# A change to a kernel

A Trainium2 kernel in raw Bass. Each change is traced through the code before it is run; then its result is given, and at the end why.

## The inputs

From the reference program:

~~~python
D_MODEL = 1024
BATCH = 1
SEQ = 512
DEPTH = 2
N_EVEN = (DEPTH + 1) // 2
N_ODD = DEPTH // 2
NORM_EPS = 1e-6
D_FF = 4 * D_MODEL
LRU_WIDTH = D_MODEL // 2
LRU_BLOCKS = 8
LRU_BLOCK = LRU_WIDTH // LRU_BLOCKS
CONV_WIDTH = 4
LRU_C = 8.0
RWKV_WIDTH = D_MODEL // 2
RWKV_HEAD = 64
RWKV_HEADS = RWKV_WIDTH // RWKV_HEAD
DECAY_LORA = 64
AAA_LORA = 64
GATE_LORA = 128
RWKV_LN_EPS = 64e-5
RWKV_COLS = 3 * RWKV_WIDTH + DECAY_LORA + AAA_LORA + GATE_LORA
AB_IN = 2 * LRU_WIDTH + RWKV_COLS
RET_HEADS = 4
RET_QK = D_MODEL
RET_V = 2 * D_MODEL
RET_DK = RET_QK // RET_HEADS
RET_DV = RET_V // RET_HEADS
RET_CHUNK = 128
RET_EPS = 1e-6
ROPE_BASE = 10000.0
RET_IN = 2 * RET_QK + 2 * RET_V
kernel_name = "hybrid_rglru_rwkv7_retention_trunk"
~~~

The reference program's inputs, by name, type and shape:

~~~text
x: float32 [1, 512, 1024]
norm_mix_pre: float32 [2, 1024]
norm_mix_post: float32 [2, 1024]
norm_ffn_pre: float32 [2, 1024]
norm_ffn_post: float32 [2, 1024]
ffn_w_in: float32 [2, 1024, 4096]
ffn_w_out: float32 [2, 4096, 1024]
ab_w_in: float32 [1, 1024, 2816]
ab_w_out: float32 [1, 1024, 1024]
lru_conv_w: float32 [1, 4, 512]
lru_conv_b: float32 [1, 512]
lru_wa: float32 [1, 8, 64, 64]
lru_ba: float32 [1, 512]
lru_wx: float32 [1, 8, 64, 64]
lru_bx: float32 [1, 512]
lru_lambda: float32 [1, 512]
rwkv_mu: float32 [1, 1792]
rwkv_w0: float32 [1, 512]
rwkv_w2: float32 [1, 64, 512]
rwkv_a0: float32 [1, 512]
rwkv_a2: float32 [1, 64, 512]
rwkv_g2: float32 [1, 128, 512]
rwkv_k_k: float32 [1, 512]
rwkv_k_a: float32 [1, 512]
rwkv_r_k: float32 [1, 512]
rwkv_ln_w: float32 [1, 512]
rwkv_ln_b: float32 [1, 512]
ret_w_in: float32 [1, 1024, 6144]
ret_w_out: float32 [1, 2048, 1024]
~~~

## The kernel

This version passes the check below. Parts that the changes do not touch are left out, as marked.

~~~python
from contextlib import ExitStack
import numpy as np
import concourse.bass as bass
from concourse import mybir
F32 = mybir.dt.float32
F32R = mybir.dt.float32r
ALU = mybir.AluOpType
ACT = mybir.ActivationFunctionType
P = 128
D = 1024
T = 512
KT = D // P
TT = T // P
FF = 4 * D
EPS = 1e-6
C = 64
NCH = T // C
# ... lines 18 to 23 left out
CHUNK = 2048
# ... lines 25 to 47 left out
K_EYE, K_EYE2, K_HEAD1, K_HEADS = 0, 128, 192, 194
K_D16T, K_D16, K_O, K_LT, K_LE = (322 + 64 * i for i in range(5))
K_RESET = 322 + 64 * 5
NCONST = K_RESET + T
R_COS, R_SIN, R_DECAY = 0, T, 2 * T
NRET = 2 * T + RET_HEADS * T
SERIES = {
    "low_rank_products": "lin_w lin_a lin_g",
# ... lines 56 to 70 stand in the diff
    "head_outputs": "yc ln_inv yn y_affine y_bonus yb_ready",
}
SERIES_OF = {name: (group, k, len(names.split())) for group, names in SERIES.items()
             for k, name in enumerate(names.split())}
def constants():
    c = np.zeros((P, NCONST), np.float32)
    row, col = np.arange(P)[:, None] % C, np.arange(C)[None, :]
    c[:, K_EYE:K_EYE + P] = np.eye(P)
    c[:, K_EYE2:K_EYE2 + C] = row == col
    head = np.arange(P) // C
    c[:, K_HEAD1:K_HEAD1 + 2] = head[:, None] == np.arange(2)[None, :]
    c[:, K_HEADS:K_HEADS + P] = head[:, None] == head[None, :]
    for at, r, k in ((K_D16T, col, row), (K_D16, row, col)):
        c[:, at:at + C] = (r > k) & (r // 16 == k // 16)
    c[:, K_O:K_O + C] = (row > col) & (row // 16 != col // 16)
    c[:, K_LT:K_LT + C] = row < col
    c[:, K_LE:K_LE + C] = row <= col
    c[:, K_RESET:] = np.arange(T)[None, :] % C != 0
# ... lines 89 to 98 left out
class Count:
# ... lines 100 to 104 left out
    def now(self, b):
        return self.n[b]
def trunk_kernel(nc, x, weights, pairs, vectors, const, ret_const, last_gain, out):
    with ExitStack() as ctx:
        def sb(name, cols, dt=F32):
            return ctx.enter_context(nc.sbuf_tensor(name, [P] + (cols if isinstance(cols, list) else [cols]), dt))
        sems = {}
        def S(name):
            name = SERIES_OF.get(name, (name,))[0]
            if name not in sems:
                sems[name] = ctx.enter_context(nc.semaphore(name))
            return sems[name]
        def nth(name, n):
            if name not in SERIES_OF:
                return S(name), n
            _, place, size = SERIES_OF[name]
            return S(name), (n - 1) * size + place + 1
# ... lines 122 to 125 left out
        XH = sb("XH", [KT, T], F32R)
        XL = sb("XL", [KT, T], F32R)
# ... lines 128 to 130 left out
        for i in range(RING):
            at = ring + i * 8 * CHUNK
            raw.append(nc.alloc_sbuf_tensor_at(f"raw{i}", [P, CHUNK], F32, offset=at))
            WL.append(nc.alloc_sbuf_tensor_at(f"WL{i}", [P, CHUNK], F32R, offset=at))
            WH.append(nc.alloc_sbuf_tensor_at(f"WH{i}", [P, CHUNK], F32R, offset=at + 4 * CHUNK))
        cst = sb("cst", NCONST)
# ... lines 137 to 146 left out
        class Place:
            def __init__(self, at=start):
                self.at = at
            def __call__(self, name, cols, dt=F32):
                cols = cols if isinstance(cols, list) else [cols]
                t = nc.alloc_sbuf_tensor_at(name, [P] + cols, dt, offset=self.at)
                self.at += (int(np.prod(cols)) * 4 + 31) // 32 * 32
                assert self.at <= start + ARENA, (name, self.at - start)
                return t
        norm = Place()
        sq, sums, hn = norm("sq", [KT, T]), norm("sums", [2, T]), norm("hn", [2, T])
# ... lines 158 to 167 stand in the diff
        BDa, BDx = ab("BDa", P), ab("BDx", P)
        kkm, kkroot, kkinv, lnroot, lninv, PC = (ab(n, 8) for n in
                                                 ("kkm", "kkroot", "kkinv", "lnroot", "lninv", "PC"))
        ffn = Place(NORM)
        AH, AL = ffn("AH", [KT, T], F32R), ffn("AL", [KT, T], F32R)
        relu, squared = ffn("relu", [2, T]), ffn("squared", [2, T])
        hT, gain_row = ffn("hT", [TT, D]), ffn("gain_row", D)
        uT = nc.alloc_sbuf_tensor_at("uT", [P, TT, D], F32, offset=start)
# ... lines 176 to 179 left out
        for i in range(2):
            at = re.at
            over = Place(at)
            qH, kH = over(f"qH{i}", [2, T], F32R), over(f"kH{i}", [2, T], F32R)
            qL, kL = over(f"qL{i}", [2, T], F32R), over(f"kL{i}", [2, T], F32R)
            over = Place(at + 16 * T)
# ... lines 186 to 190 left out
            yv.append(nc.alloc_sbuf_tensor_at(f"yv{i}", [P, 4, T], F32, offset=re.at))
            BL.append(re(f"BL{i}", [4, T], F32R))
        VH = re("VH", [TT, T], F32R)
        VL = nc.alloc_sbuf_tensor_at("VL", [P, TT, T], F32R, offset=start + 16 * T)
        SC_AT, NSC = [0, 512, 896, 1152], 1280
        SH = re("SH", NSC, F32R)
        Sc = nc.alloc_sbuf_tensor_at("Sc", [P, NSC], F32, offset=re.at)
# ... lines 198 to 204 stand in the diff
        head1 = cst[:, K_HEAD1:K_HEAD1 + 2]
        ones1 = vec[:, NVEC - 1:NVEC]
        X = [(XH[:, kt, :], XL[:, kt, :]) for kt in range(KT)]
        A = [(AH[:, kt, :], AL[:, kt, :]) for kt in range(KT)]
        B = [[(BH[i][:, k, :], BL[i][:, k, :]) for k in range(4)] for i in range(2)]
        def chunked(t):
            return t[:].rearrange("p (c t) -> p c t", t=C)
        def table(k):
            return cst[:, k:k + C][:, None, :].to_broadcast([P, NCH, C])
# ... lines 214 to 220 left out
        def first_half_hi(act, c):
            act.wait_ge(S(f"half_loaded{c}"), 16)
            nc.scalar.activation(WH[c][:, :CHUNK // 2], raw[c][:, :CHUNK // 2], ACT.Copy).then_inc(S("half_hi"), 1)
        def second_half_hi(act, c):
            act.wait_ge(S(f"raw_loaded{c}"), 16)
            nc.scalar.activation(WH[c][:, CHUNK // 2:], raw[c][:, CHUNK // 2:], ACT.Copy).then_inc(S("w_hi"), 1)
# ... lines 227 to 234 left out
        def split_hi(act, c):
            if c < ALL_CHUNKS:
                i, n = c % RING, size(c)
                act.wait_ge(S(f"raw_loaded{i}"), c // RING * 16 + 16)
                nc.scalar.activation(WH[i][:, :n], raw[i][:, :n], ACT.Copy).then_inc(S("w_hi"), 1)
        def split_lo(dve, c):
            if c < ALL_CHUNKS:
                i, n = c % RING, size(c)
                dve.wait_ge(S("w_hi"), c + 1)
                nc.vector.tensor_tensor(WL[i][:, :n], raw[i][:, :n], WH[i][:, :n], ALU.subtract).then_inc(S("w_lo"), 1)
# ... lines 245 to 249 left out
        def columns(c, j, rows=KT, width=2 * P):
            return [wtile(c, k, j * P, width) for k in range(rows)]
        def units(pe, use, banks, ws, xs, left=0, tile_ready=None, part=None):
# ... lines 253 to 256 left out
            for k, (xh, xl) in enumerate(xs):
# ... lines 258 to 261 left out
                for b, w in zip(banks, ws):
                    wh, wl = w[k]
                    first = k == (part[0] if part else 0) and b == banks[0]
                    mm = pe.matmul(bank[b][:], wh, xh, start=(k == 0), stop=False)
                    if first and left > 0:
                        mm.then_inc(S("chunk_left"), 1)
                    mm = pe.matmul(bank[b][:], wh, xl, start=False, stop=False)
                    if first and left > 1:
                        mm.then_inc(S("chunk_left"), 1)
                    mm = pe.matmul(bank[b][:], wl, xh, start=False, stop=(k == len(xs) - 1))
                    if k == len(xs) - 1:
                        mm.then_inc(S(f"acc_full{b}"), 1)
        def token_sums(pe, b, src, first, last):
            for t in range(TT):
                mm = pe.matmul(bank[b][:, t:t + 1], src[:, t * P:(t + 1) * P], ones1, start=(first and t == 0),
                               stop=(last and t == TT - 1), skip_group_check=True)
            return mm
        def spread(pe, b, src):
            for t in range(TT):
                mm = pe.transpose(bank[b][:, t * P:(t + 1) * P], src[:, t:t + 1].to_broadcast([P, P]), eye)
# ... lines 282 to 402 left out
        def turn_h_pe(pe, t):
            for kt in range(KT):
                mm = pe.transpose(bank[4 + 2 * (t % 2) + kt // 4][:, kt % 4 * P:(kt % 4 + 1) * P],
# ... lines 406 to 412 left out
        def out_by_token_pe(pe, use, c, done):
            for n, banks in enumerate(TOKEN_BANKS):
# ... lines 415 to 418 left out
                for half in range(2):
                    cj = c + 4 + 2 * n + half
                    chunk_ready(pe, cj)
                    for t, b in enumerate(banks):
                        tok = slice(t * P, (t + 1) * P)
                        for k in range(4):
# ... lines 425 to 428 left out
                            mm = pe.matmul(bank[b][:], AH[:, kt, tok], wh, start=(kt == 0), stop=False)
# ... lines 430 to 432 left out
                            mm = pe.matmul(bank[b][:], AL[:, kt, tok], wh, start=False, stop=(kt == KT - 1))
# ... lines 434 to 491 left out
        def ffn_pe(pe, use, c0, m, layer):
            for q in range(QUARTERS):
# ... lines 494 to 497 left out
                for j in range(0, 8 if layer else 16, 2):
                    cj = c + j // 2
                    if q == 0 and j == 0:
                        chunk_ready(pe, cj + 1)
                        ws = [columns(cj + k // 2, k % 2) for k in range(4)]
                        ready = x_tiles(pe, m)
# ... lines 504 to 512 left out
                    for k in range(2):
                        left = 0 if k else 2 if q == 0 and j == 4 else 1
# ... lines 515 to 550 left out
        def ffn_dve(dve, use, c0, m, layer):
            dve.wait_ge(S("rb_ready"), m + 1)
            for q in range(QUARTERS):
                done = 8 * QUARTERS * layer + 8 * q
                for j in range(8 if layer else 16):
# ... lines 556 to 574 left out
                    if j % 2 == 0 and (q or j):
                        split_lo(dve, c0 + 8 * q + j // 2 + 2)
                if layer:
                    out_by_token_dve(dve, use, c0 + 8 * q, q)
        UNITS = {"k": (0, 1), "r": (0, 0), "v": (1, 0), "ax": (1, 1), "ag": (2, 0)}
        ROWS = (slice(0, C), slice(C, P))
# ... lines 581 to 584 left out
        def in_unit(pe, use, name, pair, part=(0, KT)):
            k, half = UNITS[name]
# ... lines 587 to 590 left out
            units(pe, use, [in_bank(name, pair)], [columns(c, half, KT, P if name == "ag" else 2 * P)], X,
                  1 if new and part[0] == 0 and (name != "k" or pair == 0) else 0, part=part)
        def in_evac(dve, use, name, pair):
            b = in_bank(name, pair)
            n = use.next(b)
            dve.wait_ge(S(f"acc_full{b}"), n)
            if pair:
                dve.wait_ge(*nth({"r": "r_mixed", "k": "k_mixed", "v": "v_mixed", "ax": "lru_in",
                                  "ag": "ya_ready"}[name], pair))
# ... lines 600 to 614 stand in the diff
                               start=(t == 0), stop=(t == TT - 1), skip_group_check=True)
            mm.then_inc(S(signal), 1)
        def head_spread(pe, b, src, signal):
            for t in range(TT):
                for j, rows in enumerate(ROWS):
                    mm = pe.matmul(bank[b][rows, t * P:(t + 1) * P],
                                   src[:, 2 * t + j:2 * t + j + 1].to_broadcast([P, C]), eye,
                                   start=True, stop=True)
            mm.then_inc(S(signal), 1)
        LAST = PAIRS - 1
        def out_bank(m, pair):
            return (2, 5, 6, 7, 1, 0, 4, 3)[m] if pair == LAST else (1, 0, 3, 4)[m % 4] if pair == LAST - 1 else (m + 1) % 2
        def y_tile(pe, pair):
            def ready(k):
                pe.wait_ge(S("yb_lo" if k else "ya_lo"), pair + 1)
            return ready
        def out_units(pe, use, pair, ms=range(KT)):
# ... lines 632 to 636 left out
            ys = [(yH[y][:, k, :], yL[y][:, k, :]) for k in range(2)]
            if pair == LAST:
                units(pe, use, [out_bank(m, pair) for m in range(4)], ws[:4], ys, 1, y_tile(pe, pair))
            for m in ms:
                if pair < LAST or m >= 4:
                    units(pe, use, [out_bank(m, pair)], [ws[m]], ys, 1 if m == 0 and pair < LAST - 1 else 0,
                          y_tile(pe, pair) if m == 0 else None)
        def front_pe(pe, use, p):
            def need(*names):
                for name in names:
                    pe.wait_ge(*nth(name, p + 1))
            def was(*names):
                for name in names:
                    pe.wait_ge(*nth(name, p))
            def low_ranks():
                w = pp[p % 2]
                pe.wait_ge(S(f"pp_loaded{p % 2}"), 16 * (p // 2) + 16)
                pe.matmul(bank[3][:], w[0:C, P_W2A2:P_W2A2 + P], lora[0:C, :], start=True, stop=True).then_inc(S("lin_w"), 1)
                pe.matmul(bank[4][:], w[C:P, P_W2A2:P_W2A2 + P], lora[C:P, :], start=True, stop=True).then_inc(S("lin_a"), 1)
            if p == PAIRS:
                out_units(pe, use, LAST - 1, (0,))
                was("ys")
                pe.matmul(bank[5][:], heads, Zt[:], start=True, stop=True).then_inc(S("y_sum"), 1)
# ... lines 660 to 676 left out
            else:
                low_ranks()
                was("ys")
                pe.matmul(bank[5][:], heads, Zt[:], start=True, stop=True).then_inc(S("y_sum"), 1)
                in_unit(pe, use, "k", p, (0, 3))
                was("yc_sq")
                head_sums(pe, 6, ARK, "y_var")
# ... lines 684 to 693 left out
            head_spread(pe, 5, kkinv, "kk_spread")
# ... lines 695 to 703 left out
            pe.wait_ge(S("gate_blocks"), 4 * p + 4)
            pe.matmul(bank[3][:], BDa[:], lax[:], start=True, stop=True).then_inc(S("gate_r"), 1)
            pe.matmul(bank[4][:], BDx[:], lax[:], start=True, stop=True).then_inc(S("gate_i"), 1)
            in_unit(pe, use, "ag", p)
            if 0 < p < LAST:
                out_units(pe, use, p - 1)
        def chunks_pe(pe, use, p):
# ... lines 711 to 789 stand in the diff
                for name in names:
                    act.wait_ge(*nth(name, p + 1))
            def was(*names):
                for name in names:
                    act.wait_ge(*nth(name, p))
            def evac(name, dst, b, ready, func=ACT.Copy, **kw):
                need(name)
# ... lines 797 to 803 stand in the diff
                evac("lin_a", W[4], 4, "iclr", ACT.Sigmoid, bias=pv(Q_A0, p))
            if p:
                was("yc")
                nc.scalar.activation(ARK[:], Vt[:], ACT.Square).then_inc(S("yc_sq"), 1)
                was("y_var")
                nc.scalar.activation(lnroot[:], bank[6][:, 0:8], ACT.Sqrt, bias=epsc[:, 1:2],
                                     scale=1.0 / C).then_inc(S("ln_root"), 1)
# ... lines 811 to 826 left out
            if p:
                was("yb_ready")
                nc.scalar.activation(yH[(p - 1) % 2][:, 1, :], Zt[:], ACT.Copy).then_inc(S("yb_hi"), 1)
            if p < PAIRS:
# ... lines 831 to 833 left out
                evac("lin_g", gout, 2, "g_out")
                evac("gate_r", ARB, 3, "lru_r", ACT.Sigmoid, bias=pv(Q_BA, p))
                evac("gate_i", Bt, 4, "lru_i", ACT.Sigmoid, bias=pv(Q_BX, p))
                need("lru_r")
                nc.scalar.activation(Kt[:], ARB[:], ACT.Tanh, scale=sp[:, 10, p:p + 1]).then_inc(S("lru_tanh"), 1)
                need("lru_tanh")
                nc.scalar.activation(ARB[:], ARB[:], ACT.Exp, scale=sp[:, 11, p:p + 1]).then_inc(S("lru_a"), 1)
                nc.scalar.activation(Kt[:], Kt[:], ACT.Sqrt).then_inc(S("lru_root"), 1)
                need("lru_scale")
                nc.scalar.activation(Uag[:], Uag[:], ACT.Gelu_apprx_tanh).then_inc(S("gelu"), 1)
                if p in FILLED:
                    ya_high(act, p)
                    split_hi(act, 4 * p + 4)
        FILLED = range(1, LAST)
        def ya_high(act, p):
            act.wait_ge(*nth("ya_ready", p + 1))
            nc.scalar.activation(yH[p % 2][:, 0, :], Bt[:], ACT.Copy).then_inc(S("ya_hi"), 1)
        def chunks_act(act, use, p):
# ... lines 852 to 877 stand in the diff
            U, dst, k = MIXES[name]
            mu = V_MIX + k * PAIRS + p
            nc.vector.tensor_tensor(mixdiff[:], U[:, 0:T], U[:, 1:T + 1], ALU.subtract).then_inc(S(name + "_diff"), 1)
            dve.wait_ge(S(name + "_diff"), p + 1)
            nc.vector.scalar_tensor_tensor(dst[:], mixdiff[:], vec[:, mu:mu + 1], U[:, 1:T + 1], ALU.mult,
                                           ALU.add).then_inc(S(name + "_mixed"), 1)
        def front_dve(dve, use, p):
            def need(*names):
                for name in names:
                    dve.wait_ge(*nth(name, p + 1))
            def was(*names):
                for name in names:
                    dve.wait_ge(*nth(name, p))
            def conv():
                nc.vector.tensor_scalar(lax[:], Uax[:, 0:T], pv(Q_CW, p), pv(Q_CB, p), ALU.mult, ALU.add).then_inc(S("conv"), 1)
                for k in range(1, 4):
                    dve.wait_ge(S("conv"), 3 * p + k)
                    nc.vector.scalar_tensor_tensor(lax[:], Uax[:, k:k + T], pv(Q_CW + k, p), lax[:], ALU.mult,
                                                   ALU.add).then_inc(S("lru_in" if k == 3 else "conv"), 1)
            def normalized():
                was("ln_spread", "yc")
                nc.vector.tensor_tensor(O[:], Vt[:], bank[7][:], ALU.mult).then_inc(S("yn"), 1)
                was("yn")
                nc.vector.tensor_scalar(O[:], O[:], pv(Q_LNW, p - 1), pv(Q_LNB, p - 1), ALU.mult,
                                        ALU.add).then_inc(S("y_affine"), 1)
                was("y_affine", "bonus")
                nc.vector.tensor_tensor(O[:], O[:], bonus[:], ALU.add).then_inc(S("y_bonus"), 1)
                was("y_bonus", "g_out")
                nc.vector.tensor_tensor(Zt[:], O[:], gout[:], ALU.mult).then_inc(S("yb_ready"), 1)
# ... lines 907 to 910 left out
            def head_centred():
                was("ys", "y_sum")
                nc.vector.scalar_tensor_tensor(Vt[:], bank[5][:], -1.0 / C, Zt[:], ALU.mult,
                                               ALU.add).then_inc(S("yc"), 1)
# ... lines 915 to 938 left out
            nc.vector.tensor_tensor_scan(W[5][:], cst[:, K_RESET:K_RESET + T], W[3][:], 0.0, ALU.mult,
                                         ALU.add).then_inc(S("cumlog"), 1)
# ... lines 941 to 943 left out
            nc.vector.tensor_scalar(X2[:], W[4][:], -1.0, pv(Q_KA, p), ALU.add, ALU.mult).then_inc(S("k_factor"), 1)
# ... lines 945 to 947 left out
                shift_mix(dve, p, "k")
                normalized()
            need("kk_sum")
            nc.vector.tensor_scalar(kkm[:], bank[6][:, 0:8], 1e-24, None, ALU.max).then_inc(S("kk_floor"), 1)
            need("k_factor", "k_mixed")
            nc.vector.scalar_tensor_tensor(X2[:], X2[:], 1.0, W[1][:], ALU.add, ALU.mult).then_inc(S("k_new"), 1)
            need("k_new", "dec_inv", "kk_sum")
# ... lines 955 to 960 stand in the diff
            need("dec", "r_mixed")
            nc.vector.tensor_tensor(Rd[:], W[0][:], W[8][:], ALU.mult).then_inc(S("rd_ready"), 1)
            need("cumlog_before")
            nc.vector.scalar_tensor_tensor(W[3][:], W[0][:], pv(Q_RK, p), X2[:], ALU.mult,
                                           ALU.mult).then_inc(S("rk_ready"), 1)
            nc.vector.tensor_copy(PC[:], chunked(W[8])[:, :, C - 1]).then_inc(S("pc_ready"), 1)
            need("kk_spread")
# ... lines 968 to 970 left out
            nc.vector.scalar_tensor_tensor(W[5][:], W[11][:], -1.0, W[10][:], ALU.mult,
                                           ALU.mult).then_inc(S("z_ready"), 1)
            nc.vector.tensor_tensor(mixdiff[:], W[11][:], W[4][:], ALU.mult).then_inc(S("b_plain"), 1)
            need("b_plain")
            nc.vector.tensor_tensor(W[6][:], mixdiff[:], W[9][:], ALU.mult).then_inc(S("b_ready"), 1)
# ... lines 976 to 980 left out
            for dst, k in ((BDa, P_WA), (BDx, P_WX)):
                for j, rows in enumerate(ROWS):
                    nc.vector.tensor_copy(dst[rows, j * C:(j + 1) * C],
                                          pp[p % 2][rows, k:k + C]).then_inc(S("gate_blocks"), 1)
            in_evac(dve, use, "ax", p)
            conv()
            split_lo(dve, 4 * p + 3)
# ... lines 988 to 991 left out
            nc.vector.tensor_tensor(bonus[:], W[2][:], bank[7][:], ALU.mult).then_inc(S("bonus"), 1)
            need("lru_i", "lru_in")
            nc.vector.tensor_tensor(Bt[:], Bt[:], lax[:], ALU.mult).then_inc(S("lru_iu"), 1)
            in_evac(dve, use, "ag", p)
            need("lru_a", "lru_root")
            nc.vector.scalar_tensor_tensor(Kt[:], ARB[:], 1.0, Kt[:], ALU.add, ALU.mult).then_inc(S("lru_scale"), 1)
            if p in FILLED:
# ... lines 999 to 1007 left out
        def lru_drive(dve, p):
            dve.wait_ge(*nth("lru_scale", p + 1))
            dve.wait_ge(*nth("lru_iu", p + 1))
            nc.vector.tensor_tensor(Kt[:], Kt[:], Bt[:], ALU.mult).then_inc(S("lru_drive"), 1)
        def lru_scan(dve, p):
            dve.wait_ge(*nth("lru_drive", p + 1))
            nc.vector.tensor_tensor_scan(Bt[:], ARB[:], Kt[:], 0.0, ALU.mult, ALU.add).then_inc(S("lru_h"), 1)
        def ya_out(dve, p):
            dve.wait_ge(*nth("lru_h", p + 1))
            dve.wait_ge(*nth("gelu", p + 1))
            nc.vector.tensor_tensor(Bt[:], Bt[:], Uag[:], ALU.mult).then_inc(S("ya_ready"), 1)
        def ya_low(dve, p):
            dve.wait_ge(*nth("ya_hi", p + 1))
            nc.vector.tensor_tensor(yL[p % 2][:, 0, :], Bt[:], yH[p % 2][:, 0, :], ALU.subtract).then_inc(S("ya_lo"), 1)
        def chunks_dve(dve, use, p):
# ... lines 1023 to 1082 stand in the diff
                pool.dma_start(pp[(p + 1) % 2][:], pairs[p + 1]).then_inc(S(f"pp_loaded{(p + 1) % 2}"), 16)
        def mixers_ab(eng, use, front, chunks):
            for p in range(PAIRS):
                front(eng, use, p)
                chunks(eng, use, p)
            front(eng, use, PAIRS)
        def last_out_pe(pe, use):
# ... lines 1090 to 1095 left out
        def last_out_dve(dve, use):
# ... lines 1097 to 1100 left out
            split_lo(dve, FFN0_CHUNK + 1)
# ... lines 1102 to 1111 left out
        def ret_pe(pe, use, m):
            for hd in range(RET_HEADS):
# ... lines 1114 to 1117 left out
                cols = [columns(c, 0), columns(c, 1), columns(c + 1, 0), columns(c + 1, 1)]
                if hd == 0:
                    chunk_ready(pe, c + 1)
                    ready = x_tiles(pe, m)
# ... lines 1122 to 1127 left out
                else:
# ... lines 1129 to 1135 left out
                    for b in (2, 3, 4, 5):
                        pe.wait_ge(S(f"acc_free{b}"), use.now(b))
                for half in range(2):
                    cv = c + 2 + half
                    chunk_ready(pe, cv)
                    for k in range(4):
                        kt = half * 4 + k
                        wh, wl = (w[cv % RING][:, k * T:(k + 1) * T] for w in (WH, WL))
                        for t in range(TT):
                            tok = slice(t * P, (t + 1) * P)
                            mm = pe.matmul(bank[2 + t][:], XH[:, kt, tok], wh, start=(kt == 0), stop=False)
                            if k == 0 and t == 0:
                                mm.then_inc(S("chunk_left"), 1)
                            mm = pe.matmul(bank[2 + t][:], XH[:, kt, tok], wl, start=False, stop=False)
                            if k == 0 and t == 0 and half == 0 and hd == 0:
                                mm.then_inc(S("chunk_left"), 1)
                            mm = pe.matmul(bank[2 + t][:], XL[:, kt, tok], wh, start=False, stop=(kt == KT - 1))
# ... lines 1153 to 1163 left out
                for J in range(TT):
                    tok, n = slice(J * P, (J + 1) * P), T - J * P
                    for k in range(2):
                        pe.matmul(bank[2 + J][:, 0:n], kH[:, k, tok], qH[:, k, J * P:], start=(k == 0), stop=False)
                        pe.matmul(bank[2 + J][:, 0:n], kH[:, k, tok], qL[:, k, J * P:], start=False, stop=False)
                        mm = pe.matmul(bank[2 + J][:, 0:n], kL[:, k, tok], qH[:, k, J * P:], start=False, stop=(k == 1))
                    mm.then_inc(S("scores"), 1)
                gate(1)
                for E in range(4):
                    dv = slice(E * P, (E + 1) * P)
                    for J in range(TT):
                        to, at = bank[2 + E][:, J * P:], slice(SC_AT[J], SC_AT[J] + T - J * P)
# ... lines 1176 to 1179 left out
                        mm = pe.matmul(to, VL[:, J, dv], SH[:, at], start=False, stop=(J == TT - 1),
# ... lines 1181 to 1190 left out
                def b_tile(hd):
                    def ready(k):
# ... lines 1193 to 1218 left out
        def ret_act(act, use, m):
            for hd in range(RET_HEADS):
# ... lines 1221 to 1243 left out
                for J in range(TT):
                    at = slice(SC_AT[J], SC_AT[J] + T - J * P)
# ... lines 1246 to 1276 left out
        def ret_dve(dve, use, m):
# ... lines 1278 to 1283 left out
            for hd in range(RET_HEADS):
# ... lines 1285 to 1326 left out
                for J in range(TT):
                    dve.wait_ge(S("scores"), n4 + J + 1)
                    at = R_DECAY + T * hd
                    nc.vector.tensor_tensor(Sc[:, SC_AT[J]:SC_AT[J] + T - J * P], bank[2 + J][:, 0:T - J * P],
                                            rc[:, at:at + T - J * P], ALU.mult).then_inc(S("decayed"), 1)
                for J in range(TT):
                    at = slice(SC_AT[J], SC_AT[J] + T - J * P)
# ... lines 1334 to 1433 left out
        def _(pe):
# ... lines 1435 to 1437 left out
            first = [columns(0, 0), columns(0, 1)]
# ... lines 1439 to 1567 left out
def weight_stream(a):
# ... lines 1569 to 1573 left out
    def pair_in(p):
        col = {"ax": p * P, "ag": W2 + p * P, "r": 2 * W2 + p * P, "k": 3 * W2 + p * P, "v": 4 * W2 + p * P}
        for one, two in (("r", "k"), ("v", "ax")):
            both = np.concatenate([ab_in[:, s(col[one], P)], ab_in[:, s(col[two], P)]], axis=1)
# ... lines 1578 to 1580 left out
    def pair_out(p):
        rows = np.concatenate([ab_out[s(p * P, P)], ab_out[s(W2 + p * P, P)]], axis=0)
# ... lines 1583 to 1588 left out
    def mlp(layer):
        w1, w2 = a["ffn_w_in"][layer], a["ffn_w_out"][layer]
# ... lines 1591 to 1605 left out
        for half in range(2):
            chunks.append(tile_rows(r_in, s(half * D // 2, D // 2), s(2 * D + hd * T, T)))
        for half in range(2):
            chunks.append(tile_rows(r_in, every, s(4 * D + hd * T + half * 2 * P, 2 * P)))
        for half in range(2 if hd else 0):
# ... lines 1611 to 1654 left out
~~~

## The check

Each version is built for the chip and then run in the instruction-level simulator with its race detector on. The run must end, and the outputs must be finite and agree with the reference within bounds. A version can fail by a data race, a semaphore race, a deadlock, NaN or inf, wrong values, a read of memory that it has not written, or a refusal by the build. The simulator fills memory that was never written with NaN and refuses most reads of bytes that still belong to an earlier tile.

## Change 1, to the kernel above

~~~diff
--- before.py
+++ after.py
@@ -56,15 +56,16 @@
     "key_norms": "kk_sum kk_spread rk_sum",
     "head_norms": "y_sum y_var ln_spread",
     "gate_products": "gate_r gate_i",
-    "chunk_products": "azb_t azb z_turned v_turned m2 m2_t azk_t ark_t m4 m4_t e2 x2 e4 m8 k_turned e8 b_turned "
-                      "po po_t yz yx po2 arb_t sol_t w1 w2 gg qq",
+    "chunk_products": "azb azb_t azb_n m2 m2_t z_turned m4 e2 azk_t m8 e4 v_turned e8 x2 po po_t yz k_turned po2 t1z t1x "
+                      "b_turned w1 w2 gg qq",
     "low_rank_factors": "decay_rate iclr g_out",
     "decay_powers": "dec_inv dec dec_before",
     "key_roots": "kk_sq kk_root",
     "head_squares": "ys yc_sq ln_root",
-    "copied_by_act": "z_by_token v_by_token m2_s m4_s x2_s m8_s k_by_token b_by_token po_s yz_s yx_s w1_s",
+    "copied_by_act": "m2_s z_by_token m4_s m4_ts e4_s v_by_token dt_s x2_s po_s yz_s yx_s k_by_token t1z_s b_by_token w1_s",
     "lru_factors": "lru_r lru_i lru_tanh lru_a lru_root gelu",
-    "summed_by_dve": "nt nn o m2_ts azk ark m4_ts e2_s e4_s dt_s po_ts po2_s arb sol_s w2_s g_s q_s",
+    "summed_by_dve": "nn nt o nt_n m2_ts arb m4_i e2_s azk m8_i ark po_ts ipt ip2 t1x_s w2_s g_s q_s",
+    "unit_added_by_pool": "nt_i e1",
     "key_vectors": "cumlog cumlog_before k_factor kk_floor k_new kd_ready kk_inv rd_ready rk_ready pc_ready kk_ready "
                    "z_ready b_plain b_ready bonus",
     "lru_steps": "lru_iu lru_scale lru_drive lru_h ya_ready",
@@ -158,10 +159,19 @@
         sum_a, sum_b = sums[:, 0, :], sums[:, 1, :]
         NORM = norm.at
         ab = Place()
-        W = [ab(f"W{i}", T) for i in range(12)]
+        W = [None] * 12
+        for i in (0, 1, 2, 3, 6, 7, 8, 9, 4, 10, 11):
+            W[i] = ab(f"W{i}", T)
+        def both(name, first):
+            return nc.alloc_sbuf_tensor_at(name, [P, 2, T], F32, offset=ab.at - first)
+        unit_squared = both("unit_squared", 6 * T * 2)
+        W[5], Rd = ab("W5", T), ab("Rd", T)
+        z_r = both("z_r", 4 * T * 2)
         yH, yL = ([ab(f"{n}{i}", [2, T], F32R) for i in range(2)] for n in ("yH", "yL"))
-        Zt, Bt, Kt, Vt, ARB, ARK, X2, O = (ab(n, T) for n in ("Zt", "Bt", "Kt", "Vt", "ARB", "ARK", "X2", "O"))
-        bonus, gout, Rd, mixdiff = (ab(n, T) for n in ("bonus", "gout", "Rd", "mixdiff"))
+        Zt, X2 = ab("Zt", T), ab("X2", T)
+        z_x = both("z_x", 4 * T * 2)
+        Bt, Kt, Vt, ARB, ARK, O = (ab(n, T) for n in ("Bt", "Kt", "Vt", "ARB", "ARK", "O"))
+        bonus, gout, mixdiff = (ab(n, T) for n in ("bonus", "gout", "mixdiff"))
         lora, gate_in, lax, Uag = (ab(n, T) for n in ("lora", "gate_in", "lax", "Uag"))
         Ur, Uk, Uv, Uax = (ab(n, T + w) for n, w in (("Ur", 1), ("Uk", 1), ("Uv", 1), ("Uax", 3)))
         pp = [ab(f"pp{i}", NPAIR) for i in range(2)]
@@ -198,7 +208,8 @@
         SL = re("SL", NSC, F32R)
         rc = re("rc", NRET)
         ysq = hn
-        bank = [ctx.enter_context(nc.psum_tensor(f"bank{i}", [P, T], F32)) for i in range(8)]
+        twin = [ctx.enter_context(nc.psum_tensor(f"bank{2 * i}", [P, 2 * T], F32)) for i in range(4)]
+        bank = [twin[i // 2][:, i % 2 * T:(i % 2 + 1) * T] for i in range(8)]
         eye = cst[:, K_EYE:K_EYE + P]
         eye2 = cst[:, K_EYE2:K_EYE2 + C]
         heads = cst[:, K_HEADS:K_HEADS + P]
@@ -600,15 +611,62 @@
             dst = {"r": Ur[:, 1:], "k": Uk[:, 1:], "v": Uv[:, 1:], "ax": Uax[:, 3:], "ag": Uag[:]}[name]
             nc.vector.tensor_tensor(dst, bank[b][:], rB[:], ALU.mult).then_inc(S(f"acc_free{b}"), 1)
             dve.wait_ge(S(f"acc_free{b}"), n)
-        def by_chunk(pe, b, lhsT, rhs, signal, left=0):
-            for c in range(NCH):
-                cols = slice(c * C, (c + 1) * C)
-                for rows in ROWS:
-                    mm = pe.matmul(bank[b][rows, cols], lhsT[rows, cols], rhs[rows, :] if rhs is eye2 else rhs[rows, cols],
-                                   start=True, stop=True)
-                    if left and c == 0 and rows is ROWS[0]:
-                        mm.then_inc(S("chunk_left"), 1)
+        CH = [(i, par, j) for i in range(NCH // 2) for par in range(2) for j in range(2)]
+        def square(half, i):
+            at = half * (T // 2) + i * C
+            return slice(at, at + C)
+        def vectors_to_t(pe, pr, lhsT, rhs, signal, left=0):
+            for n, (i, par, j) in enumerate(CH):
+                rows, cols = ROWS[j], slice((2 * i + par) * C, (2 * i + par + 1) * C)
+                mm = pe.matmul(bank[2 * pr + j][ROWS[par], i * C:(i + 1) * C], lhsT[rows, cols], rhs[rows, cols],
+                               start=True, stop=True)
+                if left and n == 0:
+                    mm.then_inc(S("chunk_left"), 1)
             mm.then_inc(S(signal), 1)
+        def two_sums(pr, j, par, i):
+            return bank[2 * pr + j][ROWS[par], :].rearrange("p (w x) -> p w x", w=2)[:, :, i * C:(i + 1) * C]
+        def two_vectors_to_t(pe, pr, lhsT, rhs, signal):
+            for i, par, j in CH:
+                rows, cols = ROWS[j], slice((2 * i + par) * C, (2 * i + par + 1) * C)
+                mm = pe.matmul(two_sums(pr, j, par, i), lhsT[rows, cols], rhs[rows, :, cols], start=True, stop=True)
+            mm.then_inc(S(signal), 1)
+        def two_turned(pe, pr, lhsT, rhs, signal):
+            for i, par, j in CH:
+                rows, cols = ROWS[j], square(par, i)
+                mm = pe.matmul(two_sums(pr, j, par, i), lhsT[rows, cols], rhs[rows, :, cols], start=True, stop=True)
+            mm.then_inc(S(signal), 1)
+        def by_token(pe, b, vector, signal):
+            for i in range(NCH // 2):
+                mm = pe.transpose(bank[b][:, i * P:(i + 1) * P], vector[:, i * P:(i + 1) * P], eye)
+            mm.then_inc(S(signal), 1)
+        def vectors_to_n(pe, b, lhsT, rhs, signal):
+            for i, par, j in CH:
+                rows, cols = ROWS[j], slice((2 * i + par) * C, (2 * i + par + 1) * C)
+                mm = pe.matmul(bank[b][rows, square(par, i)], lhsT[rows, cols], rhs[rows, cols], start=True, stop=True)
+            mm.then_inc(S(signal), 1)
+        def turned(pe, pr, lhsT, rhs, signal):
+            for i, par, j in CH:
+                rows, cols = ROWS[j], square(par, i)
+                mm = pe.matmul(bank[2 * pr + j][ROWS[par], i * C:(i + 1) * C], lhsT[rows, cols], rhs[rows, cols],
+                               start=True, stop=True)
+            mm.then_inc(S(signal), 1)
+        def kept(pe, b, lhsT, rhs, signal):
+            for i, par, j in CH:
+                rows, cols = ROWS[j], square(par, i)
+                mm = pe.matmul(bank[b][rows, cols], lhsT[rows, cols], rhs[rows, cols], start=True, stop=True)
+            mm.then_inc(S(signal), 1)
+        def of_twin(pr, w=0):
+            return twin[pr][:].rearrange("p (b x) -> p b x", b=2)[:, :, w * T // 2:(w + 1) * T // 2]
+        def halves(t):
+            return t[:].rearrange("p (b x) -> p b x", b=2)
+        def blocks_of_twin(pr, w=0):
+            return twin[pr][:].rearrange("p (b x t) -> p b x t", b=2, t=C)[:, :, w * NCH // 2:(w + 1) * NCH // 2, :]
+        def blocks(t):
+            return t[:].rearrange("p (b i t) -> p b i t", b=2, t=C)
+        def by_parity(t):
+            return t[:].rearrange("p (i b t) -> p b i t", b=2, t=C)
+        def table4(k):
+            return cst[:, k:k + C][:, None, None, :].to_broadcast([P, 2, NCH // 2, C])
         def head_sums(pe, b, src, signal):
             for t in range(TT):
                 mm = pe.matmul(bank[b][:, 2 * t:2 * t + 2], src[:, t * P:(t + 1) * P], head1,
@@ -711,79 +769,93 @@
             def need(*names):
                 for name in names:
                     pe.wait_ge(*nth(name, p + 1))
-            need("z_ready", "b_ready", "kk_spread")
-            by_chunk(pe, 5, W[6], W[5], "azb_t", 1)
-            by_chunk(pe, 6, W[5], W[6], "azb")
-            need("bonus")
-            by_chunk(pe, 7, W[5], eye2, "z_turned")
-            need("g_out")
-            by_chunk(pe, 2, W[2], eye2, "v_turned")
-            need("nt", "nn", "lru_r", "lru_i")
-            by_chunk(pe, 3, W[0], W[1], "m2")
-            by_chunk(pe, 4, W[1], W[0], "m2_t")
+            need("z_ready", "b_ready", "kk_spread", "bonus")
+            vectors_to_t(pe, 3, W[5], W[6], "azb", 1)
+            need("lru_i", "rd_ready")
+            two_vectors_to_t(pe, 2, W[6], z_r, "azb_t")
+            pe.wait_ge(S("acc_free1"), use.now(1))
+            vectors_to_n(pe, 1, W[6], W[5], "azb_n")
+            need("nn", "nt", "g_out", "lru_r")
+            turned(pe, 1, W[0], W[1], "m2")
+            need("o")
+            turned(pe, 3, W[1], W[0], "m2_t")
+            need("nt_n")
+            by_token(pe, 1, W[5], "z_turned")
+            need("m2_s", "m2_ts")
+            turned(pe, 1, W[10], W[9], "m4")
+            need("e1")
+            two_turned(pe, 3, W[9], unit_squared, "e2")
+            need("arb")
+            two_vectors_to_t(pe, 2, W[7], z_r, "azk_t")
+            need("m4_s", "m4_ts", "m4_i")
+            turned(pe, 1, W[0], W[11], "m8")
+            need("e2_s")
+            turned(pe, 3, W[1], W[10], "e4")
             need("z_by_token")
-            by_chunk(pe, 7, W[7], W[5], "azk_t")
-            need("v_by_token")
-            by_chunk(pe, 2, W[7], Rd, "ark_t")
-            need("m2_s", "m2_ts")
-            by_chunk(pe, 3, W[10], W[9], "m4")
-            by_chunk(pe, 4, W[9], W[10], "m4_t")
-            need("e1", "o")
-            by_chunk(pe, 6, W[9], W[4], "e2")
+            by_token(pe, 1, W[2], "v_turned")
+            need("m8_i", "e4_s")
+            turned(pe, 1, W[9], W[5], "e8")
             need("azk", "v_by_token")
-            by_chunk(pe, 5, W[8], Vt, "x2")
-            need("m4_s", "e2_s", "ark")
-            by_chunk(pe, 2, W[11], W[5], "e4")
-            need("m4_ts")
-            by_chunk(pe, 3, W[3], W[11], "m8")
-            by_chunk(pe, 7, W[7], eye2, "k_turned")
-            need("m8_s", "e4_s")
-            by_chunk(pe, 6, W[8], W[2], "e8")
-            need("x2_s")
-            by_chunk(pe, 5, W[6], eye2, "b_turned")
+            kept(pe, 1, W[8], Vt, "x2")
             need("dt_s")
-            by_chunk(pe, 2, W[0], O, "po")
-            by_chunk(pe, 4, O, W[0], "po_t")
-            by_chunk(pe, 3, W[0], Zt, "yz")
+            turned(pe, 3, W[2], O, "po")
+            turned(pe, 1, O, W[2], "po_t")
+            need("x2_s", "ark")
+            two_turned(pe, 2, W[2], z_x, "yz")
+            by_token(pe, 1, W[7], "k_turned")
+            need("po_s", "po_ts")
+            kept(pe, 6, W[0], W[1], "po2")
+            need("yz_s", "ipt")
+            kept(pe, 7, W[4], W[10], "t1z")
+            need("yx_s")
+            kept(pe, 2, W[4], W[11], "t1x")
             need("k_by_token")
-            by_chunk(pe, 7, W[0], X2, "yx")
-            need("po_s", "po_ts")
-            by_chunk(pe, 6, W[9], W[1], "po2")
-            need("b_by_token")
-            by_chunk(pe, 5, W[6], Rd, "arb_t")
-            need("po2_s")
-            by_chunk(pe, 2, W[3], W[9], "sol_t")
-            need("yz_s", "yx_s", "sol_s")
-            by_chunk(pe, 3, W[5], W[10], "w1")
-            by_chunk(pe, 4, W[5], W[11], "w2")
-            need("arb", "w1_s")
-            by_chunk(pe, 7, W[7], Bt, "gg")
-            by_chunk(pe, 6, W[7], ARB, "qq")
-            need("w2_s")
-            for c in range(NCH):
-                cols = slice(c * C, (c + 1) * C)
+            by_token(pe, 1, W[6], "b_turned")
+            need("t1z_s", "ip2")
+            turned(pe, 2, W[8], W[0], "w1")
+            need("t1x_s")
+            turned(pe, 3, W[8], W[1], "w2")
+            need("w1_s", "b_by_token")
+            turned(pe, 1, W[7], Bt, "gg")
+            turned(pe, 2, W[7], lax, "qq")
+            need("w2_s", "k_by_token")
+            def over_tokens(c):
+                i, par = c // 2, c % 2
+                rows = ROWS[par]
+                for j in range(2):
+                    cols = square(j, i)
+                    if c < NCH - 1:
+                        to = bank[1 + par][ROWS[j], i * C:(i + 1) * C]
+                        pe.matmul(to, Bt[rows, cols], W[9][rows, cols], start=True, stop=False)
+                        mm = pe.matmul(to, Kt[rows, cols], Vt[rows, cols], start=False, stop=(c == 0))
+                if c == 0:
+                    mm.then_inc(S("state_full"), 1)
+                for j in range(2):
+                    cols = square(j, i)
+                    to = bank[6 + par][ROWS[j], i * C:(i + 1) * C]
+                    pe.matmul(to, W[9][rows, cols], lax[rows, cols], start=True, stop=False)
+                    mm = pe.matmul(to, Vt[rows, cols], ARK[rows, cols], start=False, stop=(c == 0))
+                mm.then_inc(S("over_tokens"), 1)
+            over_tokens(0)
+            need("g_s")
+            over_tokens(1)
+            need("q_s")
+            for c in range(1, NCH):
+                i, par = c // 2, c % 2
                 prev = slice((c - 1) * C, c * C)
+                pe.wait_ge(S("over_tokens"), NCH * p + c + 1)
+                pe.wait_ge(S("state"), (NCH - 1) * p + c)
                 if c < NCH - 1:
                     for rows in ROWS:
-                        pe.matmul(bank[3 + c % 2][rows, cols], Bt[rows, cols], W[9][rows, cols], start=True, stop=False)
-                        mm = pe.matmul(bank[3 + c % 2][rows, cols], Kt[rows, cols], Vt[rows, cols], start=False, stop=(c == 0))
-                    if c == 0:
-                        mm.then_inc(S("state_full"), 1)
+                        mm = pe.matmul(bank[1 + par][rows, i * C:(i + 1) * C], W[11][rows, square(par, i)], W[3][rows, prev],
+                                       start=False, stop=True)
+                    mm.then_inc(S("state_full"), 1)
                 for rows in ROWS:
-                    pe.matmul(bank[2][rows, cols], W[9][rows, cols], ARB[rows, cols], start=True, stop=False)
-                    mm = pe.matmul(bank[2][rows, cols], Vt[rows, cols], ARK[rows, cols], start=False, stop=(c == 0))
-                if c == 1:
-                    need("g_s", "q_s")
-                if c:
-                    pe.wait_ge(S("state"), (NCH - 1) * p + c)
-                    if c < NCH - 1:
-                        for rows in ROWS:
-                            mm = pe.matmul(bank[3 + c % 2][rows, cols], W[11][rows, cols], W[3][rows, prev],
-                                           start=False, stop=True)
-                        mm.then_inc(S("state_full"), 1)
-                    for rows in ROWS:
-                        mm = pe.matmul(bank[2][rows, cols], W[3][rows, prev], W[10][rows, cols],
-                                       start=False, stop=True)
+                    mm = pe.matmul(bank[6 + par][rows, i * C:(i + 1) * C], W[3][rows, prev], W[10][rows, square(par, i)],
+                                   start=False, stop=True)
+                if c < NCH - 1:
+                    pe.wait_ge(S("over_tokens"), NCH * p + c + 1)
+                    over_tokens(c + 1)
             mm.then_inc(S("y_heads"), 1)
         def front_act(act, use, p):
             def need(*names):
@@ -797,7 +869,7 @@
                 nc.scalar.activation(dst[:], bank[b][:], func, **kw).then_inc(S(ready), 1)
             if p:
                 was("y_heads")
-                nc.scalar.activation(Zt[:], bank[2][:], ACT.Copy).then_inc(S("ys"), 1)
+                nc.scalar.activation(by_parity(Zt), blocks_of_twin(3), ACT.Copy).then_inc(S("ys"), 1)
             if p < PAIRS:
                 act.wait_ge(S(f"pp_loaded{p % 2}"), 16 * (p // 2) + 16)
                 evac("lin_w", W[3], 3, "decay_rate", ACT.Sigmoid, bias=pv(Q_W0, p))
@@ -852,26 +924,37 @@
             def need(*names):
                 for name in names:
                     act.wait_ge(*nth(name, p + 1))
-            def evac(name, dst, b, ready):
+            def evac(name, dst, pr, ready):
                 need(name)
-                nc.scalar.activation(dst[:], bank[b][:], ACT.Copy).then_inc(S(ready), 1)
-            evac("z_turned", Zt, 7, "z_by_token")
-            evac("v_turned", Vt, 2, "v_by_token")
-            evac("m2", W[9], 3, "m2_s")
+                nc.scalar.activation(halves(dst), of_twin(pr), ACT.Copy).then_inc(S(ready), 1)
+            def evac_bank(name, dst, b, ready):
+                need(name)
+                nc.scalar.activation(dst[:], bank[b], ACT.Copy).then_inc(S(ready), 1)
+            def evac_tokens(name, dst, b, ready):
+                need(name)
+                nc.scalar.activation(blocks(dst), by_parity(bank[b]), ACT.Copy).then_inc(S(ready), 1)
+            evac("m2", W[9], 1, "m2_s")
+            evac_tokens("z_turned", Zt, 1, "z_by_token")
+            evac("m4", W[11], 1, "m4_s")
+            need("e2")
+            nc.scalar.activation(halves(W[0]), of_twin(3, 1), ACT.Copy).then_inc(S("m4_ts"), 1)
+            need("azk_t")
+            evac("e4", W[5], 3, "e4_s")
+            evac_tokens("v_turned", Vt, 1, "v_by_token")
+            evac("e8", W[2], 1, "dt_s")
+            evac_bank("x2", X2, 1, "x2_s")
+            evac("po", W[0], 3, "po_s")
+            if p not in FILLED:
+                ya_high(act, p)
+            evac("yz", W[10], 2, "yz_s")
+            nc.scalar.activation(halves(W[11]), of_twin(2, 1), ACT.Copy).then_inc(S("yx_s"), 1)
+            need("ya_lo")
+            evac_tokens("k_turned", Kt, 1, "k_by_token")
+            evac_bank("t1z", W[0], 7, "t1z_s")
+            evac_tokens("b_turned", Bt, 1, "b_by_token")
+            evac("w1", W[7], 2, "w1_s")
             if p not in FILLED:
                 split_hi(act, 4 * p + 4)
-            evac("m4", W[11], 3, "m4_s")
-            if p not in FILLED:
-                ya_high(act, p)
-            evac("x2", X2, 5, "x2_s")
-            evac("m8", W[8], 3, "m8_s")
-            need("ya_lo")
-            evac("k_turned", Kt, 7, "k_by_token")
-            evac("b_turned", Bt, 5, "b_by_token")
-            evac("po", W[1], 2, "po_s")
-            evac("yz", W[10], 3, "yz_s")
-            evac("yx", W[11], 7, "yx_s")
-            evac("w1", W[7], 3, "w1_s")
             split_hi(act, 4 * p + 5)
         MIXES = {"k": (Uk, W[1], 1), "r": (Ur, W[0], 0), "v": (Uv, W[2], 2)}
         def shift_mix(dve, p, name):
@@ -955,6 +1038,8 @@
             nc.vector.tensor_tensor(W[7][:], X2[:], W[9][:], ALU.mult).then_inc(S("kd_ready"), 1)
             need("kk_root")
             nc.vector.reciprocal(kkinv[:], kkroot[:]).then_inc(S("kk_inv"), 1)
+            if p == 1:
+                split_lo(dve, 4 * p + 1)
             split_lo(dve, 4 * p + 2)
             in_evac(dve, use, "r", p)
             shift_mix(dve, p, "r")
@@ -1023,60 +1108,62 @@
             def need(*names):
                 for name in names:
                     dve.wait_ge(*nth(name, p + 1))
-            def add(dst, a, b, name, ready):
+            def masked(dst, pr, k, name, ready, w=0):
                 need(name)
-                nc.vector.tensor_tensor(dst[:], a[:], bank[b][:], ALU.add).then_inc(S(ready), 1)
-            def masked(dst, b, k, name, ready):
+                nc.vector.tensor_tensor(blocks(dst), blocks_of_twin(pr, w), table4(k), ALU.mult).then_inc(S(ready), 1)
+            def unit_added(dst, pr, name, ready):
                 need(name)
-                nc.vector.tensor_tensor(chunked(dst), chunked(bank[b]), table(k), ALU.mult).then_inc(S(ready), 1)
-            def copied(dst, b, name, ready):
+                nc.vector.tensor_tensor(blocks(dst), blocks_of_twin(pr), table4(K_EYE2), ALU.add).then_inc(S(ready), 1)
+            def copied(dst, pr, name, ready):
                 need(name)
-                nc.vector.tensor_copy(dst[:], bank[b][:]).then_inc(S(ready), 1)
-            masked(W[0], 5, K_D16T, "azb_t", "nt")
-            masked(W[1], 6, K_D16, "azb", "nn")
-            masked(O, 6, K_O, "azb", "o")
-            if p not in FILLED:
+                nc.vector.tensor_copy(halves(dst), of_twin(pr)).then_inc(S(ready), 1)
+            masked(W[1], 3, K_D16, "azb", "nn")
+            masked(W[0], 2, K_D16T, "azb_t", "nt")
+            masked(O, 3, K_O, "azb", "o")
+            need("azb_n")
+            nc.vector.tensor_tensor(chunked(W[4]), chunked(bank[1]), table(K_D16T), ALU.mult).then_inc(S("nt_n"), 1)
+            copied(W[10], 3, "m2_t", "m2_ts")
+            need("lru_iu")
+            masked(lax, 2, K_LE, "azb_t", "arb", 1)
+            need("m4_s")
+            unit_added(W[1], 1, "m4", "m4_i")
+            need("m4_ts", "nt_i", "e2")
+            nc.vector.tensor_tensor(blocks(W[10]), blocks_of_twin(3), blocks(W[3]), ALU.add).then_inc(S("e2_s"), 1)
+            masked(W[8], 2, K_LT, "azk_t", "azk")
+            unit_added(W[9], 1, "m8", "m8_i")
+            masked(ARK, 2, K_LE, "azk_t", "ark", 1)
+            if p in FILLED:
+                split_lo(dve, 4 * p + 4)
+            else:
                 lru_drive(dve, p)
                 lru_scan(dve, p)
-            copied(W[10], 4, "m2_t", "m2_ts")
-            masked(W[8], 7, K_LT, "azk_t", "azk")
-            masked(ARK, 2, K_LE, "ark_t", "ark")
-            if p not in FILLED:
                 ya_out(dve, p)
-            copied(W[3], 4, "m4_t", "m4_ts")
-            need("e1")
-            add(W[5], W[4], 6, "e2", "e2_s")
-            need("e2_s")
-            add(W[2], W[5], 2, "e4", "e4_s")
+            copied(W[1], 1, "po_t", "po_ts")
+            unit_added(W[4], 1, "po_t", "ipt")
             if p not in FILLED:
                 ya_low(dve, p)
-            need("e4_s")
-            add(W[0], W[2], 6, "e8", "dt_s")
-            split_lo(dve, 4 * p + 4)
-            copied(W[9], 4, "po_t", "po_ts")
-            need("po_s")
-            add(W[3], W[1], 6, "po2", "po2_s")
-            masked(ARB, 5, K_LE, "arb_t", "arb")
-            need("ipt")
-            add(W[5], W[4], 2, "sol_t", "sol_s")
-            copied(W[9], 4, "w2", "w2_s")
-            need("gg")
-            nc.vector.tensor_tensor(chunked(W[11]), chunked(bank[7]), table(K_EYE2), ALU.add).then_inc(S("g_s"), 1)
-            need("rd_ready")
-            add(W[10], Rd, 6, "qq", "q_s")
+            need("po2")
+            nc.vector.tensor_tensor(chunked(W[8]), chunked(bank[6]), table(K_EYE2), ALU.add).then_inc(S("ip2"), 1)
+            need("t1x")
+            nc.vector.tensor_copy(W[1][:], bank[2][:]).then_inc(S("t1x_s"), 1)
+            copied(W[9], 3, "w2", "w2_s")
+            unit_added(W[11], 1, "gg", "g_s")
+            need("qq", "rd_ready")
+            nc.vector.tensor_tensor(blocks(W[10]), by_parity(Rd), blocks_of_twin(2), ALU.add).then_inc(S("q_s"), 1)
             need("pc_ready")
             for c in range(NCH - 1):
-                cols = slice(c * C, (c + 1) * C)
                 dve.wait_ge(S("state_full"), (NCH - 1) * p + c + 1)
-                nc.vector.tensor_scalar(W[3][:, cols], bank[3 + c % 2][:, cols], PC[:, c:c + 1], None,
-                                        ALU.mult).then_inc(S("state"), 1)
-            split_lo(dve, 4 * p + 5)
+                nc.vector.tensor_scalar(W[3][:, c * C:(c + 1) * C], bank[1 + c % 2][:, c // 2 * C:(c // 2 + 1) * C],
+                                        PC[:, c:c + 1], None, ALU.mult).then_inc(S("state"), 1)
+            if p not in FILLED:
+                split_lo(dve, 4 * p + 4)
+            if p:
+                split_lo(dve, 4 * p + 5)
         def chunks_pool(pool, p):
             pool.wait_ge(*nth("nt", p + 1))
-            nc.gpsimd.tensor_tensor(chunked(W[4]), chunked(W[0]), table(K_EYE2), ALU.add).then_inc(S("e1"), 1)
-            pool.wait_ge(*nth("e2_s", p + 1))
-            pool.wait_ge(*nth("po_ts", p + 1))
-            nc.gpsimd.tensor_tensor(chunked(W[4]), chunked(W[9]), table(K_EYE2), ALU.add).then_inc(S("ipt"), 1)
+            nc.gpsimd.tensor_tensor(chunked(W[3]), chunked(W[0]), table(K_EYE2), ALU.add).then_inc(S("nt_i"), 1)
+            pool.wait_ge(*nth("nt_n", p + 1))
+            nc.gpsimd.tensor_tensor(chunked(W[4]), chunked(W[4]), table(K_EYE2), ALU.add).then_inc(S("e1"), 1)
         def front_pool(pool, p):
             if p and p + 1 < PAIRS:
                 pool.wait_ge(*nth("y_affine", p))
~~~

### Trace

1. The diff, hunk by hunk.
- SERIES: new order for `chunk_products` (25 names), `copied_by_act` (15), `summed_by_dve` (18); new group `unit_added_by_pool` (`nt_i e1`).
- Arena: W order 0,1,2,3,6,7,8,9,4,10,11,5, then Rd; views `unit_squared`, `z_r`, `z_x`, each [P,2,T].
- PSUM: four `twin` tensors [P,1024]; `bank[i]` become slices.
- `by_chunk` replaced by `vectors_to_t`, `two_vectors_to_t`, `two_turned`, `by_token`, `vectors_to_n`, `turned`, `kept`.
- `chunks_pe`: banks 1 to 7, new semaphore `over_tokens`.
- `ys` reads twin 3.
- `chunks_act`, `chunks_dve`, `chunks_pool` rewritten; `split_lo(5)` moves into `front_dve` at p == 1.

2. Views. A tile is 2048 bytes. `unit_squared` starts 6·512·2 = 6144 bytes back from the end of W11: three tiles, so (W4, W10). `z_r` and `z_x` start 4096 back: (W5, Rd) and (Zt, X2). Who writes these bytes under the view's name? No line: writes go to `W[4]`, `W[10]`, `W[5]`, `Rd`, `Zt`, `X2`. These are fixed-address raw tensors, and the passing code never reads across names (`WL` over `raw` is rewritten as `WL` first). Whether the simulator tracks them by name is not in the printed lines; it remains a risk of a refused read, first at `two_vectors_to_t(pe, 2, W[6], z_r, "azb_t")`. Arena size is unchanged; PSUM is 4 × 4 KiB = 16 KiB.

3. Series order. PE increments: azb, azb_t, azb_n, m2, m2_t, z_turned, m4, e2, azk_t, m8, e4, v_turned, e8, x2, po, po_t, yz, k_turned, po2, t1z, t1x, b_turned, w1, w2, gg, qq. That is 26; recounting the string gives azb to e8 = 13, x2 to t1x = 8, b_turned to qq = 5, also 26. Step 1's 25 was a miscount; the order matches. ACT increments m2_s, z_by_token, m4_s, m4_ts, e4_s, v_by_token, dt_s, x2_s, po_s, yz_s, yx_s, k_by_token, t1z_s, b_by_token, w1_s: 15, in order. DVE: nn, nt, o, nt_n, m2_ts, arb, m4_i, e2_s, azk, m8_i, ark, po_ts, ipt, ip2, t1x_s, w2_s, g_s, q_s: 18, in order. Pool: nt_i, e1. A wait on a later name therefore implies the earlier ones.

4. Operand legality. `two_sums` writes [64, 2, 64] at columns i·64 and 256 + i·64 of one bank, 128 columns. Output partitions start at 0 or 64. `of_twin` reads columns of two banks with step 512 on one partition. Each DVE op has at most one PSUM input, and Pool touches only SBUF.

5. Row tiles into one bank. In `turned` and `vectors_to_t`, row tile j goes to `bank[2*pr + j]`, so the two row tiles use different banks. In `kept` and `vectors_to_n`, rows j write partitions j of one bank: different quadrants. Across calls: `over_tokens(c)` reads `ROWS[par]` and writes `bank[1+par][ROWS[j]]`, while the state matmul writes it from row tile j; `pe.wait_ge(S("over_tokens"), NCH*p + c + 1)` stands between, and the increment sits on the last matmul. After the state matmuls, `over_tokens(c+1)` uses banks of the other parity, last written in trip c−1, before `over_tokens(c)` which was waited on. Elsewhere each change of row tile on a bank passes through an evacuation wait, traced next.

6. Bank reuse, PE write after reader.
- Twin 3: azb (needs `bonus`, last reader of bank 7; bank 6's `kk_sum` reader is `kk_floor`, ahead of `z_ready` in its series) → nn, o → m2_t needs o → e2 needs m2_ts → e4 needs e2_s, m4_ts → po needs dt_s, after e4_s → po2, t1z need po_s → w2 needs t1z_s, ip2 → `over_tokens(0)` needs w2_s.
- Twin 1: m2 needs g_out, lru_r → m4 needs m2_s → m8 needs m4_s, m4_i → e8 needs m8_i → po_t needs dt_s → t1x needs ipt → gg follows t1x_s → `over_tokens(1)` (bank 2) needs g_s.
- Twin 2: azk_t needs arb → yz needs ark → w1 follows yz_s, yx_s → qq needs w1_s.
- Bank 1: acc_free1, nt_n, z_by_token, v_by_token, x2_s, k_by_token, b_by_token each precede the next writer.

7. ACT and DVE on one bank. The Trainium skill, PSUM — Partial Sum Buffer, states that two engines on one bank and quadrant collide even when both read. Twin 1 m4: DVE has `need("m4_s")` before `m4_i`. Twin 3 e2: `need("m4_ts", ...)` before `e2_s`. Twin 2: DVE alone for azb_t and azk_t, ACT alone for yz and w1, then q_s after qq. Bank 7 by ACT (t1z_s) and bank 6 by DVE (ip2) differ. `ys` reads twin 3 after `y_heads`, and the printed `head_sums(pe, 6, ...)` follows `was("ys")`.

8. SBUF hazards.
- W0: m4_ts after e2 (past m2_t); Pool's read nt_i precedes e1, which e2 needs. po_s follows m8; t1z_s follows po2.
- W1: m4_i after m4; po_ts after po_t, past e4; t1x_s after t1x, past po2.
- W10: e2_s needs e2; yz_s past e4; q_s past t1z.
- W4: nt_n after azb_n, which follows b_ready; ipt after po_t, past e2.
- W5: e4_s after e4, past azk_t and z_turned.
- W2: dt_s after e8, past v_turned. W9: m8_i past e2; w2_s past e8. W8: ip2 past x2; azk follows PE waits on rd_ready, and the `PC` copy is covered by b_ready, later in its series.
- W3: nt_i follows nt, thus azb and `bonus`, later than rk_ready; the reader of W3 on PE (`rk_sum`) precedes azb.
- `lax`: arb needs lru_iu; gate matmuls precede azb_t.
- Kt, Bt: `need("ya_lo")` precedes both evacuations. W7: w1_s after k_turned.
- `z_x`: yz needs x2_s, after z_by_token.

9. Deadlock, p = 0. DVE runs ya_out after ark, then po_ts; ACT runs ya_high after po_s; DVE's ya_low follows ipt; ACT's yz_s comes before `need("ya_lo")`. PE's po2 needs po_s, po_ts, both reachable. No cycle appears. `split_lo` order for p = 0: 2, 3, 4; p = 1: 5, 6, 7, 8, 9; `split_hi` 4, 5 at the end of `chunks_act`. Does front_pe(1) need chunk 5 before DVE reaches `split_lo(5)`? DVE arrives there after `kk_root`; the chunk index of each unit and its wait are left out. With 4p+2 split just before "r" is evacuated, the mapping cannot be formed from printed lines; this is a possible hang.

10. State loop. c = 0: bank 1 columns 0:64, state_full 1. c = 1: `over_tokens(1)` opens bank 2, PE waits state ≥ 7p+1, closes, then `over_tokens(2)` writes bank 1 columns 64:128 after DVE's read. `start=True` clears bits only of groups already closed, and j = 0, 1 are separate quadrants. c = 6: bank 1, columns 192:256. c = 7: banks 7 only, then y_heads. Eight over_tokens and seven state counts per pair agree with the waits.

11. Layouts. T-layout tiles hold parity on partitions and head on halves; `turned` swaps to N and back. With B = azb transposed and masked: m2 = B²ᵀ (N), m2_t = B², e2 = B²(I+B) from N operands: W9 comes from lhsT W0 = nt, rhs W1 = nn, as in the old code, so W9ᵀ matches W4's orientation; the sum with W3 = I + nt agrees. e4 = (I+m4)ᵀ·e2, e8 = (I+m8)ᵀ·e4, with m8 = W0ᵀ·W11 in m4's orientation. The solve (I+po²)ᵀ-applied after ipt reproduces the old product, since these factors commute.

12. Weighing. No certain fault follows from the printed lines. Possible ones, by first meeting: the aliased read of `z_r`, the moved `split_lo(5)`, a bank conflict with left-out lines. The riskiest new access is the state matmul onto `over_tokens` output, closed by `pe.wait_ge(S("over_tokens"), NCH * p + c + 1)`. The forecast is a pass, with moderate confidence.

Verdict before the run: it passes the check (chance of passing: 60 in 100).

### Result

The version read memory that it had not written, or went out of bounds.

~~~text
RuntimeError: Attempt to read data for sbuf tensor z_r_76 (id: 46) accessed memory that's potentially conflicting with
  - W5_74 (line 153, 
~~~

## Trying a fix

Step 2 found this fault. `z_r_76`, id 46, is the view named there; `W5_74` is the owner that wrote the bytes, allocated at line 153 in `Place.__call__`, before the message is cut. `unit_squared` and `z_x` repeat the slip.

~~~diff
--- before.py
+++ after.py
@@ -161,14 +161,14 @@
         ab = Place()
         W = [None] * 12
-        for i in (0, 1, 2, 3, 6, 7, 8, 9, 4, 10, 11):
+        for i in (0, 1, 2, 3, 6, 7, 8, 9):
             W[i] = ab(f"W{i}", T)
-        def both(name, first):
-            return nc.alloc_sbuf_tensor_at(name, [P, 2, T], F32, offset=ab.at - first)
-        unit_squared = both("unit_squared", 6 * T * 2)
-        W[5], Rd = ab("W5", T), ab("Rd", T)
-        z_r = both("z_r", 4 * T * 2)
+        def both(name):
+            t = ab(name, 2 * T)
+            return t[:].rearrange("p (w x) -> p w x", w=2), t[:, 0:T], t[:, T:2 * T]
+        unit_squared, W[4], W[10] = both("unit_squared")
+        W[11] = ab("W11", T)
+        z_r, W[5], Rd = both("z_r")
         yH, yL = ([ab(f"{n}{i}", [2, T], F32R) for i in range(2)] for n in ("yH", "yL"))
-        Zt, X2 = ab("Zt", T), ab("X2", T)
-        z_x = both("z_x", 4 * T * 2)
+        z_x, Zt, X2 = both("z_x")
         Bt, Kt, Vt, ARB, ARK, O = (ab(n, T) for n in ("Bt", "Kt", "Vt", "ARB", "ARK", "O"))
         bonus, gout, mixdiff = (ab(n, T) for n in ("bonus", "gout", "mixdiff"))
~~~

Each pair becomes one tensor of 2·T columns, and its halves and joint view are slices of it, so writer and reader share an owner. Offsets and the arena total stay the same. The slices are indexed as `bank` slices already are. Left-out uses of the six tiles may not accept a slice, and the moved `split_lo` or wrong values may have been hidden behind this first stop; a pass is likelier than not. Chance of passing: 75 in 100.

The patched version passed the check.

`W5_74` owns only the first half of the bytes of `z_r`; the second half is that of `Rd`, which the cut message does not reach. The run confirms that the refused read is gone when each pair is one tensor and its halves are slices; it tested the three pairs only together, and the patched version was not run on a chip. By the code, the addresses, the waits and the instructions stay as they were, so the patch only quiets the check. It gives up no overlap and no part of the change.

## Why change 1 failed

The simulator refuses most reads under one tensor's name of bytes last written under another's. That rule comes from the check's description ("refuses most reads of bytes that still belong to an earlier tile"). Before the change, the overlay of `WL` on `raw` was safe because `WL` is written under its own name before any matmul reads it.

By the code only the checker objects to this read: the offsets are exact, and `need("z_ready", ...)` and `need("lru_i", "rd_ready")` order the read after both writes (not run on a chip).

The trace in hindsight. Step 2 reached the fault and did not follow it. It asked who writes the bytes under the view's name, answered "No line", and named the `azb_t` read of `z_r`. It then said: "Whether the simulator tracks them by name is not in the printed lines". The check's description, which is printed, makes the refusal likely: most reads of bytes still belonging to an earlier tile are refused. With no write to `z_r` anywhere, the refusal did not depend on the schedule. Step 12 listed it only as possible and called a different access the riskiest, and its forecast of a pass was wrong.

The offsets (6144 and 4096 bytes) and series counts (26, 15, 18) recount correctly; step 1's 25 names for `chunk_products` is a miscount, which step 3 corrects. The hang suspected in step 9 did not occur: the patched version keeps `if p == 1:` with `split_lo(dve, 4 * p + 1)`, and its simulator run ended.

To carry over. When a change lays a new `alloc_sbuf_tensor_at` tensor over existing ones to read them as one wider operand, check for each read that its bytes were last written under the new name; where they were last written under another, this simulator refuses most such reads, even when offsets and waits are right. Slices of one allocated tensor do not meet that refusal.
